# A change to a kernel

A Trainium2 kernel in raw Bass. Each change is traced through the code before it is run; then its result is given, and at the end why.

## The inputs

From the reference program:

~~~python
D_MODEL = 1024
BATCH = 1
SEQ = 256
DEPTH = 1
GRID_W = 64
NA_HEADS = 8
NA_HEAD_DIM = 64
NA_WIN_ROWS_MAX = 8
NA_WIN_COLS = 16
NA_WIDTH = NA_HEADS * NA_HEAD_DIM
MLA_HEADS = 8
MLA_Q_RANK = 256
MLA_KV_RANK = 128
MLA_NOPE_DIM = 64
MLA_ROPE_DIM = 32
MLA_V_DIM = 64
MLA_QK_DIM = MLA_NOPE_DIM + MLA_ROPE_DIM
MLA_WIDTH = MLA_HEADS * MLA_V_DIM
ROPE_THETA = 10000.0
ATTN_BLOCK = 128
IN_SPLITS = (NA_WIDTH, NA_WIDTH, NA_WIDTH, MLA_Q_RANK, MLA_KV_RANK, MLA_ROPE_DIM, D_MODEL, D_MODEL)
IN_COLS = 3 * NA_WIDTH + MLA_Q_RANK + MLA_KV_RANK + MLA_ROPE_DIM + 2 * D_MODEL
N_EXPERTS = 64
TOP_K = 8
N_GROUPS = 8
TOPK_GROUPS = 4
EXPERT_FF = 256
SHARED_FF = 256
ROUTED_SCALE = 2.5
MOE_CHUNK = 128
EPS = 1e-6
NEG_BIG = -1e30
DEPTH_2 = 2
CTX_LEN = 256
CHUNK = 128
A_HEADS = 4
A_HEAD_DIM = 128
A_W = A_HEADS * A_HEAD_DIM
B_GROUPS = 4
B_GROUP_DIM = 128
B_W = B_GROUPS * B_GROUP_DIM
AB_IN = 3 * A_W + 2 * B_W
AB_OUT = A_W + B_W
C_HEADS = 16
C_KV_HEADS = 4
C_HEAD_DIM = 64
def setup_inputs(seed=0):
    out = dict(first_inputs(seed))
    for name, value in second_inputs(seed + 1).items():
        if name != "x":
            out[name + "_2"] = value
    return out
def setup_inputs(seed=0):
    import zlib
    import numpy as np
    out = dict(_drawn_inputs(seed))
    spreads = {}
    factors = {'g_norm1': 8.0,
     'g_na_q': 8.0,
     'g_na_k': 8.0,
     'na_rpb': 8.0,
     'g_q_lat': 8.0,
     'w_uq': 3.748,
     'g_kv_lat': 8.0,
     'g_mla_q': 8.0,
     'g_mla_k': 8.0,
     'ctx_2': 4.189,
     'norm_g_2': 7.477,
     'ada_b_2': 3.0,
     'v_norm_g_2': 8.0,
     'spatial_b_2': 8.0,
     'sink_logit_2': 8.0,
     'final_g_2': 2.884}
    for name, (base, spread) in spreads.items():
        noise = np.random.default_rng([zlib.crc32(name.encode()), seed]).standard_normal(out[name].shape)
        drawn = base * np.exp(spread * noise) if base else spread * noise
        out[name] = __import__('jax').numpy.asarray(drawn.astype(out[name].dtype))
    for name, factor in factors.items():
        out[name] = (out[name] * factor).astype(out[name].dtype)
    return out
~~~

## The kernel

This version passes the check below. Parts that the changes do not touch are left out, as marked.

~~~python
from contextlib import ExitStack
import numpy as np
import concourse.bass as bass
from concourse import mybir
ALU = mybir.AluOpType
ACT = mybir.ActivationFunctionType
F32 = mybir.dt.float32
BF16 = mybir.dt.bfloat16
F32R = mybir.dt.float32r
I32 = mybir.dt.int32
U32 = mybir.dt.uint32
AXX = mybir.AxisListType.X
P = 128
D = 1024
KT = D // P
T = 256
TT = T // P
E = 64
# ... lines 19 to 22 left out
SLOTS = 64
ROUNDS = T // SLOTS
SLAB = 2048
# ... lines 26 to 29 left out
NONE = ROUNDS * E
GSTEP = 3 * (E + 1) + 1
# ... lines 32 to 48 left out
def slots_of(kind):
    at, out = 0, []
# ... lines 51 to 54 left out
UNITS = units()
UNIT_OF = {r: m for m, (_, ranks_of) in enumerate(UNITS) for r in ranks_of}
LAST = len(UNITS) - 1
# ... lines 58 to 85 left out
RUN = 5 * 31 + 64
# ... lines 87 to 93 left out
def offsets(widths):
    at, out = 0, {}
# ... lines 96 to 99 left out
C_AT, C_W = offsets(C_WIDTHS)
# ... lines 101 to 103 left out
def build(nc, x_d, ctx_d, consts_d, consts2_d, vecs_d, pos_d, rpb_d, spat_d, router_d, slabs_d, exp_d, out_d):
    with ExitStack() as ctx:
        def sb(name, shape, dt=F32):
            return ctx.enter_context(nc.sbuf_tensor(name, shape, dt))
        sems = {}
        def S(name):
            if name not in sems:
                sems[name] = ctx.enter_context(nc.semaphore(name))
            return sems[name]
        ring = sb("ring", [P, RING, SLAB])
        xT = sb("resid", [P, 2, KT, T])
# ... lines 115 to 122 stand in the diff
        mod2 = sb("mod2", [P, 48, 2])
        gs = sb("gs", [P, 8, 2])
# ... lines 125 to 130 stand in the diff
            if len(dims) == 2:
                v = v.rearrange("p (a b) -> p a b", a=dims[0])
            if len(dims) == 3:
                v = v.rearrange("p (a b c) -> p a b c", a=dims[0], b=dims[1])
            return v
        def cc(name, a=0, b=None):
            src, at = (cs, C_AT) if name in C_AT else (cs2, C2_AT)
            lo, hi = at[name]
            return src[:, lo + a:(hi if b is None else lo + b)]
# ... lines 140 to 156 left out
        pr = sb("pr", [P, 2, 1024])
# ... lines 158 to 189 stand in the diff
        small2 = pr[:, :, :].rearrange("p a b -> p (a b)")
        posx = small2[:, 0:2 * NONE + 2].rearrange("p (a b) -> p a b", a=2)
        gates = small2[:, 514:642].rearrange("p (a b) -> p a b", a=2)
        ranked = small2[:, 642:770].rearrange("p (a b) -> p a b", a=2)
        key_row = small2[0:64, 770:834]
        beaten = small2[0:64, 834:898]
        perm = small2[0:64, 898:962]
# ... lines 197 to 203 stand in the diff
        klist = small2[0:1, 1356:1356 + MORE + 2 * UN]
        clist = small2[0:1, 1392:1392 + MORE + 2 * UN]
# ... lines 206 to 221 left out
        pos1 = small[:, 1224:1352].rearrange("p (a b) -> p a b", a=2)
# ... lines 223 to 229 left out
        zT = ar(0, 4096, 16, 256)
        vtok = ar(4096, 1024, 2, 512)
        fa = ar(5120, 512, 2, 256)
# ... lines 233 to 236 left out
        spat = ar(11008 + C2_W + 512, 512, 4, 128)
# ... lines 238 to 244 left out
        with nc.sbuf_tensor("bias_room", [P, 8 * RUN + 1024], F32) as bias_room:
# ... lines 246 to 248 left out
        with nc.sbuf_tensor("yhalf", [P, 2, 1024], F32R) as yhalf:
            pass
        keys_room = sb("keys_room", [P, 2048])
# ... lines 252 to 257 stand in the diff
        uses = [0] * 8
        place = {}
        def full(eng, name):
            b, n = place[name]
            eng.wait_ge(psum_full[b], n + 1)
        def done(eng, name):
            b, n = place[name]
            eng.wait_ge(psum_done[b], n + 1)
        def bk(name):
            return bank[place[name][0]]
        def emptied(ins, name):
            ins.then_inc(psum_done[place[name][0]], 1)
# ... lines 270 to 275 left out
        slab_end = []
# ... lines 277 to 318 left out
        def _(pe):
            mmul = nc.tensor.matmul
            def open_group(name, b):
                if uses[b]:
                    pe.wait_ge(psum_done[b], uses[b])
                place[name] = (b, uses[b])
                uses[b] += 1
                return bank[b]
            def close_group(ins, name):
                ins.then_inc(psum_full[place[name][0]], 1)
# ... lines 329 to 340 left out
            def ada_slab(which, j):
# ... lines 342 to 348 left out
                at = 15 - r if which == "ada1" else 22 - 2 * r
                for kk in range(2):
# ... lines 351 to 353 left out
                    if kk == 1:
# ... lines 355 to 357 left out
                        else:
                            ada_reads[0] += 1
                            mm.then_inc(S("ada_read"), 1)
# ... lines 361 to 368 left out
            def side_sum(i):
                batch, r = ada_batch("ada1", SIDE[i])
                o = bk((batch, "quarters"))
                pe.wait_ge(S("ada_side"), i + 1)
# ... lines 373 to 432 left out
            def pair_of_heads(kind):
# ... lines 434 to 452 left out
                def turn(h):
                    pe.wait_ge(S(kind + "_probs"), h + 1)
                    for j in range(per):
                        name = (kind, "t", h, j)
                        o = open_group(name, 2 + h % 2 if per == 1 else (2, 3, 5)[(2 * h + j) % 3])
                        for kt in range(2):
                            for t in range(TT):
                                at = t * nk + (2 * j + kt) * P
# ... lines 461 to 707 left out
                    mm = nc.tensor.transpose(o[:, P * k:P * k + P], hT[:, 4 * g + k, 0:P], cc("ident"))
# ... lines 709 to 720 left out
            t_tiles("shg", ("shg", 0), 2, [0, 7], 256)
# ... lines 722 to 732 left out
            def shu_part(t, b, ks):
                o = open_group(("shu", t), b) if ks[0] == 0 else bk(("shu", t))
                for k in ks:
                    mm = mmul(o[:, 0:256], eight(nu)[:, k, t * P:(t + 1) * P], hT[:, k, 0:256], start=(k == 0), stop=(k == KT - 1))
# ... lines 737 to 780 stand in the diff
                for b in range(4):
# ... lines 782 to 801 left out
            def oabc(d, b):
# ... lines 803 to 812 left out
                    mm = mmul(o[:, 0:T], eight(n)[:, k, P * (d % 2):P * (d % 2) + P], y_c[:, k, :], start=(j == 0), stop=(j == KT - 1))
# ... lines 814 to 820 stand in the diff
            def tokens(o, at):
                mmul(o[:, 0:T], at[:, 0:P], cc("dft_l", 0, T), start=True, stop=False)
                return mmul(o[:, 0:T], at[:, P:2 * P], cc("dft_l", T, 2 * T), start=False, stop=True)
            def shared_sums(m):
                w, n = take_slab(("shd", 0))
# ... lines 826 to 834 stand in the diff
                    return
# ... lines 836 to 867 left out
                elif kind == "fa":
# ... lines 869 to 882 stand in the diff
            def context_steps(m, half):
                for n, (kind, i) in enumerate(AFTER_HALF.get((m, half), [])):
                    context_step(m, kind, i, 7 - n % 2)
            def unit(m):
# ... lines 887 to 911 stand in the diff
                                r = ranks_of[g]
                                mm = mmul(og[at:at + n_slots, 0:3], chosen[m % 2][:, t, at:at + n_slots], g3[:, t, 3 * r:3 * r + 3],
                                          start=(t == 0), stop=(t == 1))
                        close_group(mm, ("gate", m))
                    else:
                        close_group(mm, ("gu", m))
# ... lines 918 to 925 stand in the diff
# ... lines 926 to 928 left out
                for f in range(2):
                    nc.tensor.transpose(o[:, P * f:P * f + P], hid[:, P * f:P * f + P], cc("ident"))
# ... lines 931 to 938 stand in the diff
# ... lines 939 to 954 left out
            def more_tokens(m):
# ... lines 956 to 959 left out
                for half in range(2):
                    if half:
# ... lines 962 to 970 stand in the diff
                        mm = mmul(bank[6][64 * u:64 * u + 64, 0:3], chosen[0][:, t, 64 * u:64 * u + 64], gnow[:, t, u, :], start=(t == 0), stop=(t == 1))
                mm.then_inc(S("more_on_tensor"), 1)
                pe.wait_ge(S("more_on_scalar"), 6 * m + 2)
                for half in range(2):
                    w = [arrived(half, u) for u in range(UN)]
# ... lines 976 to 982 stand in the diff
                    nc.tensor.transpose(bank[6][:, P * f:P * f + P], hid[:, P * f:P * f + P], cc("ident"))
# ... lines 984 to 1017 left out
            for g in (0, 2, 1, 3):
                done(pe, ("sums", g))
                o = open_group(("ac", g), (5, 6, 7, 0)[g])
                for k in range(4):
                    at = 512 * (g % 2) + P * k
                    mm = nc.tensor.transpose(o[:, P * k:P * k + P], acc[:, g // 2, at:at + P], cc("ident"))
# ... lines 1024 to 1029 left out
            def z_tile(i, n):
                o = open_group(("z", i), 3 + i % 2)
                for k in range(KT):
                    mm = mmul(o[:, 0:T], eight(n)[:, k, (i % 2) * P:(i % 2 + 1) * P], hT[:, k, 0:T], start=(k == 0), stop=(k == KT - 1))
                close_group(mm, ("z", i))
# ... lines 1035 to 1041 stand in the diff
                close_group(tokens(o, fa[:, g % 2, :]), ("fb", g))
# ... lines 1043 to 1127 left out
        def _(sp):
            expert_of = {}
            def expert(r):
                if r >= E - UN:
                    return r - (E - UN)
                if r not in expert_of:
                    if not expert_of:
                        sp.wait_ge(S("ordered"), 1)
# ... lines 1136 to 1142 stand in the diff
            def load(n):
# ... lines 1144 to 1161 left out
                if n >= RING and slab_end[n - RING] == ("wo", 7):
                    done(sp, ("wo", 7))
                    sp.dma_start(first_slab, slabs_d[slabs_at["ab"] + 2].rearrange("p (k c) -> p k c", k=8)).then_inc(S("first_in"), 16)
# ... lines 1165 to 1191 left out
        def _(pool):
            g = nc.gpsimd
            g.memset(silc[:], 0.0).then_inc(S("silc_zero"), 1)
            g.memset(silc2[:], 0.0).then_inc(S("silc_zero"), 1)
# ... lines 1196 to 1220 left out
            def partial_sums(tag, side=0):
                lo, hi = T * side, T * side + T
                for k in range(1, KT - 1):
# ... lines 1224 to 1226 left out
                    g.tensor_tensor(hT[:, 0, lo:hi], hT[:, 0, lo:hi], hT[:, k, lo:hi], ALU.add).then_inc(S(tag + "_part"), 1)
            partial_sums("sq3c", side=1)
            pool.wait_ge(S("rstd_c"), 1)
            for k in range(KT):
                g.tensor_tensor(hT[:, k, T:2 * T], xT[:, 1, k, :], rstd[:, T:2 * T], ALU.mult).then_inc(S("h3c_scaled"), 1)
            partial_sums("sq2")
            g.memset(posx, -1.0).then_inc(S("moe_cleared"), 1)
            pool.wait_ge(S("x1"), 1)
            g.memset(gat3[:, 0:2 * GSTEP], 0.0).then_inc(S("moe_cleared"), 1)
            pool.dma_start(cs2, consts2_d).then_inc(S("const2_in"), 16)
            pool.dma_start(spat, spat_d).then_inc(S("const2_in"), 16)
# ... lines 1238 to 1240 left out
            for k in range(KT):
                g.tensor_scalar(gdiag[:, k, :], cc("ident"), vv("fg", k, k + 1), None, ALU.mult).then_inc(S("gain_diag"), 1)
            partial_sums("sq5")
        @block.scalar
        def _(act):
            a = nc.scalar
            steps = [0]
            def link(ins):
                steps[0] += 1
                ins.then_inc(S("act_step"), 1)
                act.wait_ge(S("act_step"), steps[0])
# ... lines 1252 to 1256 left out
            a.activation(silc2[:, :, 22:24], vv("c2").rearrange("p (a b) -> p a b", a=8), ACT.Silu).then_inc(S("silu_c"), 1)
            act.wait_ge(S("x_in"), 16)
            for k in range(KT):
                a.activation(hT[:, k, 0:256], xT[:, 0, k, :], ACT.Square).then_inc(S("sq1"), 1)
# ... lines 1261 to 1266 left out
            def root(n, src, tag, cols, parts=P):
                act.wait_ge(S(tag + "_ms"), n)
                a.activation(src[0:parts, 0:cols], src[0:parts, 0:cols], ACT.Sqrt).then_inc(S(tag + "_rt"), 1)
            root(1, rstd, "n1", 256)
            def square(tag, k, side=0):
                a.activation(hT[:, k, T * side:T * side + T], xT[:, side, k, :], ACT.Square).then_inc(S(tag), 1)
# ... lines 1273 to 1278 left out
            for i in range(4):
                ada_quarters(("first", i))
                if i == 3:
                    act.dma_start(cs[:, C_EARLY:C_W], consts_d[:, C_EARLY:C_W]).then_inc(S("const_in"), 16)
                    act.dma_start(stat[0:96, 0:256].bitcast(I32), pos_d).then_inc(S("const_in"), 16)
# ... lines 1284 to 1398 left out
            full(act, "rtT")
# ... lines 1400 to 1416 stand in the diff
                act.wait_ge(S("h3c_scaled"), k + 1)
                v = hT[:, k, T:2 * T]
                a.activation(v, v, ACT.Identity, bias=mod2[:, k, 1:2], scale=gs[:, k, 1:2]).then_inc(S("h3c"), 1)
# ... lines 1420 to 1430 stand in the diff
                    for k in range(KT):
# ... lines 1432 to 1439 left out
                elif kind == "z":
                    full(act, name)
# ... lines 1442 to 1448 stand in the diff
            def unit(m):
                for step in AFTER_HALF.get((m, 0), []):
                    context_out(*step)
                full(act, ("gu", m))
# ... lines 1453 to 1461 stand in the diff
                if m == V_UNIT:
                    root(1, bn_c[:, :, 13], "vc", 2)
                    load_table(ACT.Silu)
# ... lines 1465 to 1471 stand in the diff
                    act.wait_ge(S("more_on_tensor"), 7 * m + (c + 6))
# ... lines 1473 to 1480 stand in the diff
            more = act.value_load(more_i[0:1, 0:1], min_val=0, max_val=MORE // UN)
# ... lines 1482 to 1502 left out
            for i in range(16):
                at = (12, 4, 0, 8)[i // 4] + i % 4
# ... lines 1505 to 1562 left out
        def _(dve):
# ... lines 1564 to 1566 left out
            def link(ins):
                steps[0] += 1
                ins.then_inc(S("dve_step"), 1)
                dve.wait_ge(S("dve_step"), steps[0])
# ... lines 1571 to 1573 left out
            def bc(ap, *dims):
                return bass.AP(ap.tensor, ap.offset, [list(ap.ap[0])] + [list(d) for d in dims])
# ... lines 1576 to 1639 left out
            def weigh_slab(i):
# ... lines 1641 to 1643 left out
                at = side_sums[:, i, :]
# ... lines 1645 to 1649 left out
                last.then_inc(S("ada_side"), 1)
# ... lines 1651 to 1801 left out
            def residual(name, d, lo, hi, gate, src=None):
                at = xT[:, lo // T, d, lo % T:lo % T + hi - lo]
# ... lines 1804 to 1814 left out
            for k in range(KT):
# ... lines 1816 to 1827 stand in the diff
            link(v.tensor_tensor(sel, lg, bc(vv("ebias"), [0, 2], [1, 64]), ALU.add))
# ... lines 1829 to 1865 left out
            done(dve, "pos")
# ... lines 1867 to 1904 stand in the diff
            for t in range(2):
                full(dve, ("shu", t))
                done(dve, ("shg", t))
                emptied(v.tensor_tensor(shu[:, t, :], bk(("shu", t))[:, 0:256], shg[:, t, :], ALU.mult), ("shu", t))
            done(dve, ("shu", 0))
# ... lines 1910 to 1927 stand in the diff
                v.tensor_tensor(to[:, 1:P], src[:, 1:P], back, ALU.add)
                v.tensor_tensor(to[:, P + 1:2 * P], src[:, 1:P], back, ALU.subtract).then_inc(S(tag), 1)
            def context_out(kind, i):
                if kind == "fold":
                    ada(3)
                elif kind == "z" and i < 4:
# ... lines 1934 to 1940 stand in the diff
                    if i == 0:
# ... lines 1942 to 1963 left out
            def context_moments():
# ... lines 1965 to 1978 stand in the diff
                emptied(v.tensor_reduce(gcol, bk(("gate", m))[:, 0:3], AXX, ALU.add), ("gate", m))
# ... lines 1980 to 1991 left out
                v.tensor_copy(aT[:, :, :].rearrange("p a b -> p (a b)"), bk(("x", m))[:, 0:2 * P])
# ... lines 1993 to 1998 stand in the diff
                                           yhalf[:, 0, 512 * c:512 * c + 512].bitcast(F32), ALU.subtract)
# ... lines 2000 to 2035 left out
            def more_tokens(m):
                dve.wait_ge(S("more_done"), m + 1)
                for u in range(UN):
# ... lines 2039 to 2044 stand in the diff
                dve.wait_ge(S("more_on_tensor"), 7 * m + 3)
                v.tensor_reduce(gcol, bank[6][:, 0:3], AXX, ALU.add).then_inc(S("more_on_vector"), 1)
                dve.wait_ge(S("more_on_scalar"), 6 * m + 3)
# ... lines 2048 to 2052 left out
                v.tensor_copy(selT_more[:, :, :].rearrange("p a b -> p (a b)"), bank[6][:, 2 * P:4 * P]).then_inc(S("more_on_vector"), 1)
                for c in range(2):
                    dve.wait_ge(S("more_on_scalar"), 6 * m + (c + 4))
                    v.tensor_tensor(yrest[:, 512 * c:512 * c + 512], bank[6 + c][:, :], yparts_more[:, 0, 512 * c:512 * c + 512],
                                    ALU.subtract).then_inc(S("more_on_vector"), 1)
                dve.wait_ge(S("more_on_vector"), 7 * m + 6)
                dve.wait_ge(S("more_on_scalar"), 6 * m + 6)
                v.tensor_tensor(yparts_more[:, 2, :], yrest, yparts_more[:, 1, :], ALU.subtract).then_inc(S("more_on_vector"), 1)
# ... lines 2061 to 2092 left out
            for t in range(TT):
                v.tensor_scalar(vtok[:, t, :], vtok[:, t, :], bn[:, t, 12:13], bn[:, t, 13:14],
                                ALU.subtract, ALU.mult).then_inc(S("v_norm"), 1)
            for g in range(4):
# ... lines 2097 to 2103 stand in the diff
                emptied(v.tensor_tensor(zT[:, 4 + g, 0:T], zT[:, 4 + g, 0:T], bk(("fb", g))[:, 0:T], ALU.mult), ("fb", g))
# ... lines 2105 to 2117 left out
            for h in range(4):
                done(dve, ("z", 12 + h))
                v.tensor_tensor(zT[:, h, 0:T], zT[:, h, 0:T], zT[:, 8 + h, 0:T], ALU.mult).then_inc(S("y_a"), 1)
# ... lines 2121 to 2188 left out
        to, (lo, hi) = (c, C_AT[name]) if name in C_AT else (c2, C2_AT[name])
# ... lines 2190 to 2197 left out
    put("iota", np.tile(np.arange(P), (P, 1)))
# ... lines 2199 to 2223 left out
    for kind, ranks_of in UNITS:
        for g, _, _, n_slots in slots_of(kind):
# ... lines 2226 to 2232 left out
def kernel(**inputs):
# ... lines 2234 to 2266 left out
    part = dict(ada1=slab8(x["w_ada"][0]), ada2=np.concatenate([slab8(x["ada_w_2"][0]), slab8(x["ada_w_2"][1])]),
# ... lines 2268 to 2270 left out
                shg=slab8(x["w_sh_gate"][0]), shu=slab8(x["w_sh_up"][0]), shd=slabk(x["w_sh_down"][0], 2),
# ... lines 2272 to 2292 left out
~~~

## The check

Each version is built for the chip and then run in the instruction-level simulator with its race detector on. The run must end, and the outputs must be finite and agree with the reference within bounds. A version can fail by a data race, a semaphore race, a deadlock, NaN or inf, wrong values, a read of memory that it has not written, or a refusal by the build. The simulator fills memory that was never written with NaN and refuses most reads of bytes that still belong to an earlier tile. The race detector takes semaphore waits and drains, with what follows from them, as order. Queue order serves between TensorE's matmuls and transposes, except in the row-tile case below; on another engine it does not order a compute instruction's write after an earlier compute instruction's read, whatever the distance. It also counts as data races, when nothing orders them, two engines on one PSUM bank and 32-partition quadrant, reads included; two matmuls from different row tiles of one tiling mode into one bank and quadrant; and two Pool instructions in which different Q7 cores both read or both write the same 16 partitions, the cores being counted from each operand's start partition. A wait on an engine's compute instruction covers its earlier compute instructions. Most reads of SBUF or PSUM bytes last written under another tensor's name are refused, padding included.

## Change 1, to the kernel above

~~~diff
--- before.py
+++ after.py
@@ -115,8 +115,9 @@
         hT = sb("hT", [P, KT, 2 * T])
         cs = sb("cs", [P, C_W])
         ve = sb("ve", [P, V_W])
-        silc = sb("silc", [P, 8, 47])
-        silc2 = sb("silc2", [P, 8, 54])
+        conds = sb("conds", [P, 8 * 47 + 8 * 54])
+        silc = conds[:, 0:8 * 47].rearrange("p (a b) -> p a b", a=8)
+        silc2 = conds[:, 8 * 47:8 * 47 + 8 * 54].rearrange("p (a b) -> p a b", a=8)
         one_row = sb("one_row", [P, 47])
         quarters = sb("quarters", [P, 256])
         mod1 = sb("mod1", [P, 48])
@@ -125,6 +126,8 @@
         ones = sb("ones", [P, P])
         rstd = sb("rstd", [P, 512])
         stat = sb("stat", [P, 512])
+        with nc.sbuf_tensor("halves", [P, 2, 2, 1024], F32R) as halves:
+            pass
         arena = sb("arena", [P, ARENA])
         def ar(at, n, *dims, parts=P, lo=0):
             v = arena[lo:lo + parts, at:at + n]
@@ -158,32 +161,30 @@
         pT = sb("pT", [P, 2, 1024])
         att = sb("att", [P, 4, 8])
         small = pT[:, :, :].rearrange("p a b -> p (a b)")
-        hbf = arena[:, 0:3072].bitcast(BF16).rearrange("p (q t d) -> p q t d", q=3, t=2)
-        htok = ar(3072, 1024, 2, 512)
-        xg = ar(4096, 8 * 2 * SLOTS, 8, 2 * SLOTS)
-        chosen = [ar(5120 + 128 * n, 128).bitcast(BF16).rearrange("p (t s) -> p t s", t=2) for n in range(2)]
-        sgt = ar(5504, 256)
-        hid = ar(5760, 256)
-        aT = ar(6016, 256, 2, 128)
-        identb = ar(6400, 64).bitcast(BF16)
-        gcol = ar(6464, 1)
-        gnow = ar(6468, 6).bitcast(BF16).rearrange("p (t u q) -> p t u q", t=2, u=2)
-        yrest = ar(9952, 1024)
-        gat3 = ar(9552, GSTEP).bitcast(BF16)
+        xg3 = ar(4096, 3 * 1024, 3, 4, 256)
+        chosen = [rstd[:, 128 * n:128 * n + 128].bitcast(BF16).rearrange("p (t s) -> p t s", t=2) for n in range(2)]
+        sgt = conds[:, 0:256]
+        hid = conds[:, 256:512]
+        aT = conds[:, 512:768].rearrange("p (a b) -> p a b", a=2)
+        shu = ar(7168, 512, 2, 256)
+        yparts_more = ar(7680, 1536).bitcast(BF16).rearrange("p (q d) -> p q d", q=3)
+        selT_more = ar(9216, 128).bitcast(BF16).rearrange("p (t s) -> p t s", t=2)
+        acc = ar(7680, 2 * 1024, 2, 1024)
+        first_slab = ar(7680, SLAB, 8, 256)
+        gat3 = ar(9728, GSTEP).bitcast(BF16)
         g3 = gat3[:, 0:2 * GSTEP].rearrange("p (t c) -> p t c", t=2)
-        by_expert = ar(9940, 512, parts=64)
-        yparts_more = ar(7504, 1536).bitcast(BF16).rearrange("p (q d) -> p q d", q=3)
-        selT_more = ar(9040, 128).bitcast(BF16).rearrange("p (t s) -> p t s", t=2)
-        acc = ar(7504, 2 * 1024, 2, 1024)
-        first_slab = ar(7504, SLAB, 8, 256)
-        shg = ar(10484, 512, 2, 256)
-        shu = ar(6480, 512, 2, 256)
+        by_expert = ar(9928, 512, parts=64)
+        yrest = ar(9936, 1024)
+        shg = ar(10480, 512, 2, 256)
         y_c = pT[:, :, :].rearrange("p a (b t) -> p (a b) t", t=256)
-        vtok_c = ar(3072, 1024, 2, 512)
-        smt_c = ar(10484, 512, 2, 256)
-        bn_c = ar(10452, 32, 2, 16)
+        vtok_c = [ar(14336, 512), stat[:, :]]
+        smt_c = ar(10480, 512, 2, 256)
+        bn_c = ar(10444, 32, 2, 16)
+        def xg_of(m, kk):
+            return xg3[:, (2 * (m // 2) + kk // 4) % 3, kk % 4, P * (m % 2):P * (m % 2) + P]
         def fa_c(n):
             return hT[:, n % 2, 0:T]
+        folds_c = hT[:, 2:4, 0:T]
         folds = ar(6992, 512, 2, 256)
         def z_c(i):
             return (hT[:, 4 + i % 4, 0:T], y_c[:, 4 + i % 4, :], y_c[:, i % 4, :], hT[:, 4 + i % 4, 0:T])[i // 4]
@@ -197,7 +198,6 @@
         count_col = small2[0:64, 962:963]
         key_col = small2[0:64, 963:964]
         rank_col = small2[0:64, 964:965]
-        first2 = small2[:, 966:970].rearrange("p (a b) -> p a b", a=2)
         count_rank = small2[0:1, 970:1034]
         order = small2[0:1, 1034:1034 + E + 1].bitcast(I32)
         keys = small2[0:1, 1100:1100 + NONE]
@@ -252,6 +252,10 @@
         k2 = keys_room[:, 0:1024].rearrange("p (a b) -> p a b", a=2)
         v2 = keys_room[:, 1024:2048].rearrange("p (a b) -> p a b", a=4)
         selT = sb("selT", [P, 2, P], F32R)
+        picked = sb("picked", [P, 2, 2 * P], F32R)
+        identb = sb("identb", [P, P], BF16)[:, :]
+        gcol = sb("gcol", [P, 1])[:, :]
+        gnow = sb("gnow", [P, 2, 2, 3], BF16)
         bank = [ctx.enter_context(nc.psum_tensor(f"bank{b}", [P, 512], F32)) for b in range(8)]
         psum_full = [S(f"psum_full{b}") for b in range(8)]
         psum_done = [S(f"psum_done{b}") for b in range(8)]
@@ -737,44 +741,53 @@
                 if ks[-1] == KT - 1:
                     close_group(mm, ("shu", t))
             shu_part(0, 6, range(0, 4))
+            def turn_by_expert(name, src):
+                o = open_group(name, 2)
+                for t in range(TT):
+                    mm = nc.tensor.transpose(o[0:64, P * t:P * t + P], src[:, t, :], cc("ident"))
+                close_group(mm, name)
+            def sort_by_rank(name, of, a):
+                done(pe, of)
+                o = open_group(name, 7)
+                for t in range(TT):
+                    mm = mmul(o[:, 64 * t:64 * t + 64], by_expert[:, 256 * a + P * t:256 * a + P * t + P], perm, start=True, stop=True)
+                close_group(mm, name)
             pe.wait_ge(S("perm_made"), 1)
             o = open_group("order", 7)
             mmul(o[0:1, 0:64], cc("expert")[0:64, :], perm, start=True, stop=True)
             close_group(mmul(o[0:1, 64:128], count_col, perm, start=True, stop=True), "order")
+            turn_by_expert("slots_by_expert", pos1)
             shu_part(0, 6, range(4, KT))
+            sort_by_rank("slots_by_rank", "slots_by_expert", 0)
             shu_part(1, 5, range(KT))
             slab_end[nu] = ("shu", 1)
             pe.wait_ge(S("gates_made"), 1)
-            o = open_group("by_expert", 2)
-            for t in range(TT):
-                nc.tensor.transpose(o[0:64, P * t:P * t + P], pos1[:, t, :], cc("ident"))
-            for t in range(TT):
-                mm = nc.tensor.transpose(o[0:64, 256 + P * t:256 + P * t + P], gates[:, t, :], cc("ident"))
-            close_group(mm, "by_expert")
-            def gather(m, half):
-                o = open_group(("xg", m, half), 4)
-                if half == 0:
-                    pe.wait_ge(S("chosen_made"), m + 1)
-                if m == 0:
-                    done(pe, ("tk", half))
-                    done(pe, ("tk", 2 + half))
-                for d in range(4 * half, 4 * half + 4):
+            turn_by_expert("gates_by_expert", gates)
+            def gather(j, c):
+                name = ("xg", j, c)
+                o = open_group(name, 6 if j == 0 and c % 2 else 4)
+                if c == 0:
+                    pe.wait_ge(S("picked_made"), j + 1)
+                if j == 0:
+                    done(pe, ("tk", c // 2))
+                    done(pe, ("tk", 2 + c // 2))
+                n = P * min(2, LAST + 1 - 2 * j)
+                for d in (2 * c, 2 * c + 1):
                     for t in range(TT):
-                        for q in range(3):
-                            mm = mmul(o[:, P * (d % 4):P * (d % 4) + P], hbf[:, q, t, P * d:P * d + P],
-                                      chosen[m % 2][:, t, :], start=(t == 0 and q == 0), stop=(t == 1 and q == 2))
-                close_group(mm, ("xg", m, half))
+                        for q in range(2):
+                            mm = mmul(o[:, 256 * (d % 2):256 * (d % 2) + n], halves[:, q, t, P * d:P * d + P],
+                                      picked[:, t, 0:n], start=(t == 0 and q == 0), stop=(t == 1 and q == 1))
+                close_group(mm, name)
+            def gather_ahead(m, i):
+                if 2 * (m // 2 + 1) <= LAST:
+                    gather(m // 2 + 1, 2 * (m % 2) + i)
             gather(0, 0)
             for b in range(4):
                 open_group(("sums", b), b)
             gather(0, 1)
-            done(pe, "by_expert")
-            o = open_group("by_rank", 7)
-            for a in range(2):
-                for t in range(TT):
-                    mm = mmul(o[:, 128 * a + 64 * t:128 * a + 64 * t + 64], by_expert[:, 256 * a + P * t:256 * a + P * t + P], perm,
-                              start=True, stop=True)
-            close_group(mm, "by_rank")
+            gather(0, 2)
+            sort_by_rank("gates_by_rank", "gates_by_expert", 1)
+            gather(0, 3)
             def scatter(m, last=False):
                 done(pe, ("y", m, 0))
                 done(pe, ("y", m, 1))
@@ -814,7 +827,7 @@
                 close_group(mm, ("oabc", d))
                 if d % 2:
                     slab_end[n] = ("oabc", d)
-            def channels(o, n):
+            def channels(o, folds, n):
                 mmul(o[:, 0:P], folds[:, n % 2, 0:P], cc("dft_c", 0, P), start=True, stop=True)
                 mmul(o[:, P:2 * P], folds[:, n % 2, P:2 * P], cc("dft_c", P, 2 * P), start=True, stop=True)
                 return mmul(o[0:1, P:2 * P], folds[:, n % 2, P:P + 1], cc("dft_c", 0, P), start=True, stop=True)
@@ -826,9 +839,10 @@
                 pe.wait_ge(S("sh_act"), 1)
                 for b in range(4):
                     for f in range(2):
-                        mmul(bank[b][:, :], shu[:, f, P * (b // 2):P * (b // 2) + P],
+                        mm = mmul(bank[b][:, :], shu[:, f, P * (b // 2):P * (b // 2) + P],
                                   w[:, 1024 * f + 512 * (b % 2):1024 * f + 512 * (b % 2) + 512], start=False, stop=False)
-                slab_end[n] = ("xg", m + 1, 0)
+                mm.then_inc(S("shared_summed"), 1)
+                slab_end[n] = ("shared_summed", 1)
             def context_step(m, kind, i, b):
                 if kind == "fold":
                     ada_fold(3)
@@ -869,14 +883,14 @@
                     if i == 0:
                         pe.wait_ge(S("const2_in"), 32)
                     pe.wait_ge(S("folded_c"), i + 1)
-                    mm = channels(o, i)
+                    mm = channels(o, folds_c, i)
                 elif kind == "fb":
                     done(pe, ("fac", i))
                     mm = tokens(o, fa_c(i))
                 else:
                     pe.wait_ge(S("vc_norm"), 2)
                     for t in range(TT):
-                        mm = mmul(o[:, P * t:P * t + P], vtok_c[:, t, P * i:P * i + P], spat[:, i, :], start=True, stop=True)
+                        mm = mmul(o[:, P * t:P * t + P], vtok_c[t][:, P * i:P * i + P], spat[:, i, :], start=True, stop=True)
                 close_group(mm, (kind + "c", i))
                 if kind in ("z", "v") and i % 2 and (kind, i) != ("z", 1):
                     slab_end[held[kind]] = (kind + "c", i)
@@ -887,25 +901,26 @@
                 kind, ranks_of = UNITS[m]
                 parts = slots_of(kind)
                 o = open_group(("gu", m), 5)
-                done(pe, ("xg", m, 0))
-                done(pe, ("xg", m, 1))
                 for half in range(2):
                     w, ns = expert_slabs(m, half)
                     for k in range(KT // 2):
                         kk = KT // 2 * half + k
+                        if m % 2 == 0 and kk % 2 == 0:
+                            done(pe, ("xg", m // 2, kk // 2))
                         if k == 2:
                             mm.then_inc(S("gu_quarter"), 1)
                             for n in ns:
                                 first_end[n] = ("gu_quarter", 2 * m + half + 1)
                             second_halves(ns)
                         for g, _, at, n_slots in parts:
-                            mm = mmul(o[at:at + n_slots, :], xg[:, kk, at:at + n_slots], w[g][:, k, :], start=(kk == 0), stop=(kk == KT - 1))
+                            mm = mmul(o[at:at + n_slots, :], xg_of(m, kk)[:, at:at + n_slots], w[g][:, k, :], start=(kk == 0), stop=(kk == KT - 1))
                     if half == 0:
                         mm.then_inc(S("gu_half"), 1)
                         for n in ns:
                             slab_end[n] = ("gu_half", m + 1)
                         if m == 0:
-                            done(pe, "by_rank")
+                            done(pe, "gates_by_rank")
+                        pe.wait_ge(S("chosen_made"), m + 1)
                         og = open_group(("gate", m), 6)
                         for t in range(TT):
                             for g, _, at, n_slots in parts:
@@ -918,8 +933,7 @@
                         for n in ns:
                             slab_end[n] = ("gu", m)
                     context_steps(m, half)
-                if m < LAST:
-                    gather(m + 1, 0)
+                gather_ahead(m, 0)
                 if m:
                     scatter(m - 1)
                 o = open_group(("x", m), 6)
@@ -931,8 +945,7 @@
                 for t in range(TT):
                     mm = mmul(o[:, 2 * P + P * t:3 * P + P * t], chosen[m % 2][:, t, :], identb, start=True, stop=True)
                 close_group(mm, ("x", m))
-                if m < LAST:
-                    gather(m + 1, 1)
+                gather_ahead(m, 1)
                 done(pe, ("x", m))
                 w, ns = expert_slabs(m, 2)
                 for c in range(2):
@@ -962,9 +975,9 @@
                         pe.wait_ge(S("more_on_scalar"), 6 * m + 1)
                     for d in range(4 * half, 4 * half + 4):
                         for t in range(TT):
-                            for q in range(3):
-                                mm = mmul(bank[4][:, P * (d % 4):P * (d % 4) + P], hbf[:, q, t, P * d:P * d + P],
-                                          chosen[0][:, t, :], start=(t == 0 and q == 0), stop=(t == 1 and q == 2))
+                            for q in range(2):
+                                mm = mmul(bank[4][:, P * (d % 4):P * (d % 4) + P], halves[:, q, t, P * d:P * d + P],
+                                          picked[:, t, 0:P], start=(t == 0 and q == 0), stop=(t == 1 and q == 1))
                     mm.then_inc(S("more_on_tensor"), 1)
                 for t in range(TT):
                     for u in range(UN):
@@ -976,7 +989,7 @@
                     for k in range(KT // 2):
                         kk = KT // 2 * half + k
                         for u in range(UN):
-                            mm = mmul(bank[5][64 * u:64 * u + 64, :], xg[:, kk, 64 * u:64 * u + 64], w[u][:, k, :], start=(kk == 0), stop=(kk == KT - 1))
+                            mm = mmul(bank[5][64 * u:64 * u + 64, :], xg_of(0, kk)[:, 64 * u:64 * u + 64], w[u][:, k, :], start=(kk == 0), stop=(kk == KT - 1))
                 mm.then_inc(S("more_on_tensor"), 1)
                 pe.wait_ge(S("more_on_vector"), 7 * m + 3)
                 for f in range(2):
@@ -1035,7 +1048,7 @@
             def over_channels(g):
                 pe.wait_ge(S("folded"), g + 1)
                 o = open_group(("fa", g), 5 + g % 2)
-                close_group(channels(o, g), ("fa", g))
+                close_group(channels(o, folds, g), ("fa", g))
             def over_tokens(g):
                 done(pe, ("fa", g))
                 o = open_group(("fb", g), 0 if g % 2 else 7)
@@ -1136,7 +1149,7 @@
                     expert_of[r] = sp.value_load(order[0:1, r:r + 1], min_val=0, max_val=E - 1)
                 return expert_of[r]
             def given_back(end):
-                if end[0] in ("ada_read", "ada_side", "gu_half", "gu_quarter"):
+                if end[0] in ("ada_read", "ada_side", "gu_half", "gu_quarter", "shared_summed"):
                     sp.wait_ge(S(end[0]), end[1])
                 else:
                     full(sp, end)
@@ -1400,17 +1413,12 @@
             emptied(a.copy(rtS, bk("rtT")[:, 0:256]), "rtT")
             def first_part(gg):
                 full(act, ("tk", gg))
-                a.copy(hbf[:, 0, gg // 2, 512 * (gg % 2):512 * (gg % 2) + 512], bk(("tk", gg))[:, :]).then_inc(S("part_a"), 1)
-            def second_part(gg):
-                act.wait_ge(S("rest_a"), gg + 1)
-                a.copy(hbf[:, 1, gg // 2, 512 * (gg % 2):512 * (gg % 2) + 512], htok[:, gg % 2, :]).then_inc(S("part_b"), 1)
+                a.copy(halves[:, 0, gg // 2, 512 * (gg % 2):512 * (gg % 2) + 512], bk(("tk", gg))[:, :]).then_inc(S("part_a"), 1)
             first_part(0)
             first_part(1)
             full(act, "rt")
             emptied(a.activation(small[:, 0:128], bk("rt")[:, 0:128], ACT.Sigmoid), "rt")
             ada_quarters(3)
-            second_part(0)
-            second_part(1)
             first_part(2)
             first_part(3)
             for k in range(KT):
@@ -1420,11 +1428,13 @@
             for t in range(2):
                 full(act, ("shg", t))
                 emptied(a.activation(shg[:, t, :], bk(("shg", t))[:, 0:256], ACT.Silu), ("shg", t))
-            second_part(2)
-            second_part(3)
-            def gathered(m, half):
-                full(act, ("xg", m, half))
-                emptied(a.copy(xg[:, 4 * half:4 * half + 4, :].rearrange("p a b -> p (a b)"), bk(("xg", m, half))[:, :]), ("xg", m, half))
+            def gathered(j, c):
+                full(act, ("xg", j, c))
+                to = xg3[:, (2 * j + c // 2) % 3, 2 * (c % 2):2 * (c % 2) + 2, :]
+                if 2 * j == LAST:
+                    emptied(a.copy(to[:, :, 0:P], bk(("xg", j, c))[:, :].rearrange("p (a b) -> p a b", a=2)[:, :, 0:P]), ("xg", j, c))
+                else:
+                    emptied(a.copy(to.rearrange("p a b -> p (a b)"), bk(("xg", j, c))[:, :]), ("xg", j, c))
             def context_out(kind, i):
                 name = (kind + "c", i)
                 if kind == "squares":
@@ -1442,7 +1452,7 @@
                     emptied(a.activation(z_c(i), bk(name)[:, 0:T], ACT.Silu if i // 4 in (1, 3) else ACT.Copy), name)
                 elif kind == "v":
                     full(act, name)
-                    emptied(a.copy(vtok_c[:, i % 2, 256 * (i // 2):256 * (i // 2) + 256], bk(name)[:, 0:256]), name)
+                    emptied(a.copy(vtok_c[i % 2][:, 256 * (i // 2):256 * (i // 2) + 256], bk(name)[:, 0:256]), name)
                 elif kind == "fa":
                     full(act, name)
                     emptied(a.copy(fa_c(i), bk(name)[:, 0:T]), name)
@@ -1453,9 +1463,9 @@
                 a.activation(sgt, bk(("gu", m))[:, 0:FF], ACT.Silu).then_inc(S("silu_made"), 1)
                 for step in AFTER_HALF.get((m, 1), []):
                     context_out(*step)
-                if m < LAST:
-                    gathered(m + 1, 0)
-                    gathered(m + 1, 1)
+                if 2 * (m // 2 + 1) <= LAST:
+                    gathered(m // 2 + 1, 2 * (m % 2))
+                    gathered(m // 2 + 1, 2 * (m % 2) + 1)
                 for c in range(2):
                     full(act, ("y", m, c))
                     a.copy(yhalf[:, 0, 512 * c:512 * c + 512], bk(("y", m, c))[:, :]).then_inc(S("y1_made"), 1)
@@ -1465,7 +1475,7 @@
             def more_tokens(m):
                 for half in range(2):
                     act.wait_ge(S("more_on_tensor"), 7 * m + (half + 1))
-                    a.copy(xg[:, 4 * half:4 * half + 4, :].rearrange("p a b -> p (a b)"), bank[4][:, :]).then_inc(S("more_on_scalar"), 1)
+                    a.copy(xg3[:, half, :, 0:P], bank[4][:, :].rearrange("p (a b) -> p a b", a=4)).then_inc(S("more_on_scalar"), 1)
                 act.wait_ge(S("more_on_tensor"), 7 * m + 4)
                 a.activation(sgt, bank[5][:, 0:FF], ACT.Silu).then_inc(S("more_on_scalar"), 1)
                 for c in range(2):
@@ -1473,8 +1483,8 @@
                     a.copy(yparts_more[:, 0, 512 * c:512 * c + 512], bank[6 + c][:, :]).then_inc(S("more_on_scalar"), 1)
                 act.wait_ge(S("more_on_vector"), 7 * m + 6)
                 a.copy(yparts_more[:, 1, :], yrest).then_inc(S("more_on_scalar"), 1)
-            gathered(0, 0)
-            gathered(0, 1)
+            for c in range(4):
+                gathered(0, c)
             for m in range(LAST + 1):
                 unit(m)
             act.wait_ge(S("listed"), 1)
@@ -1816,12 +1826,8 @@
                 scale("h2", k)
             def rest_of(gg):
                 dve.wait_ge(S("part_a"), gg + 1)
-                v.tensor_tensor(htok[:, gg % 2, :], bk(("tk", gg))[:, :], hbf[:, 0, gg // 2, 512 * (gg % 2):512 * (gg % 2) + 512],
-                                ALU.subtract).then_inc(S("rest_a"), 1)
-            def third_part(gg):
-                dve.wait_ge(S("part_b"), gg + 1)
-                at = hbf[:, :, gg // 2, 512 * (gg % 2):512 * (gg % 2) + 512]
-                emptied(v.tensor_tensor(at[:, 2, :], htok[:, gg % 2, :], at[:, 1, :], ALU.subtract), ("tk", gg))
+                at = halves[:, :, gg // 2, 512 * (gg % 2):512 * (gg % 2) + 512]
+                emptied(v.tensor_tensor(at[:, 1, :], bk(("tk", gg))[:, :], at[:, 0, :].bitcast(F32), ALU.subtract), ("tk", gg))
             rest_of(0)
             rest_of(1)
             done(dve, "rt")
@@ -1867,38 +1873,47 @@
             link(v.tensor_scalar(beaten, key_row, key_col, None, ALU.is_gt))
             link(v.tensor_reduce(rank_col, beaten, AXX, ALU.add))
             v.tensor_scalar(perm, cc("iota", 0, 64)[0:64, :], rank_col, None, ALU.is_equal).then_inc(S("perm_made"), 1)
-            link(v.tensor_scalar(first2, pos1[:, :, 0:2], -1.0, None, ALU.add))
-            def choose(m):
+            def select(m, to):
                 kind, ranks_of = UNITS[m]
                 if kind == "X":
                     for r, at, n_slots in ((ranks_of[0], 0, 96), (ranks_of[1], 96, 32)):
                         src = ranked[:, :, r:r + 1]
-                        last = v.tensor_tensor(chosen[m % 2][:, :, at:at + n_slots], bc(cc("iota"), [0, 2], [1, n_slots]),
+                        last = v.tensor_tensor(to[:, :, at:at + n_slots], bc(cc("iota"), [0, 2], [1, n_slots]),
                                                bc(src, [src.ap[1][0], 2], [0, n_slots]), ALU.is_equal)
                 else:
                     G = len(ranks_of)
                     W = P // G
-                    src = ranked[:, :, ranks_of[0]:ranks_of[0] + G] if m else first2
-                    last = v.tensor_tensor(chosen[m % 2].rearrange("p t (g w) -> p t g w", g=G), bc(cc("iota"), [0, 2], [0, G], [1, W]),
+                    src = ranked[:, :, ranks_of[0]:ranks_of[0] + G]
+                    last = v.tensor_tensor(to.rearrange("p t (g w) -> p t g w", g=G), bc(cc("iota"), [0, 2], [0, G], [1, W]),
                                            bc(src, [src.ap[1][0], 2], [1, G], [0, W]), ALU.is_equal)
-                last.then_inc(S("chosen_made"), 1)
-            choose(0)
+                return last
+            def choose(m):
+                select(m, chosen[m % 2]).then_inc(S("chosen_made"), 1)
+            def pick(j):
+                if j:
+                    full(dve, ("xg", j - 1, 3))
+                for m in range(2 * j, min(2 * j + 2, LAST + 1)):
+                    last = select(m, picked[:, :, P * (m % 2):P * (m % 2) + P])
+                last.then_inc(S("picked_made"), 1)
             full(dve, "order")
             v.tensor_copy(order[0:1, 0:E], bk("order")[0:1, 0:64]).then_inc(S("ordered"), 1)
             emptied(v.tensor_copy(count_rank, bk("order")[0:1, 64:128]), "order")
-            for gg in (0, 1):
-                third_part(gg)
-                done(dve, ("tk", gg))
-                rest_of(gg + 2)
+            full(dve, "slots_by_expert")
+            emptied(v.tensor_copy(by_expert[:, 0:256], bk("slots_by_expert")[0:64, 0:256]), "slots_by_expert")
+            rest_of(2)
+            rest_of(3)
+            full(dve, "slots_by_rank")
+            emptied(v.tensor_scalar(ranked, bk("slots_by_rank")[:, 0:128].rearrange("p (a b) -> p a b", a=2), -1.0, None, ALU.add), "slots_by_rank")
+            done(dve, "slots_by_rank")
+            pick(0)
+            choose(0)
             link(v.tensor_reduce(den[:, 2:4], gates, AXX, ALU.add))
             link(v.reciprocal(den[:, 2:4], den[:, 2:4]))
             for t in range(TT):
                 last = v.tensor_scalar(gates[:, t, :], gates[:, t, :], den[:, 2 + t:3 + t], 2.5, ALU.mult, ALU.mult)
             last.then_inc(S("gates_made"), 1)
-            third_part(2)
-            third_part(3)
-            full(dve, "by_expert")
-            emptied(v.tensor_copy(by_expert, bk("by_expert")[0:64, :]), "by_expert")
+            full(dve, "gates_by_expert")
+            emptied(v.tensor_copy(by_expert[:, 256:512], bk("gates_by_expert")[0:64, 0:256]), "gates_by_expert")
             v.tensor_copy(identb, cc("ident")).then_inc(S("ident_made"), 1)
             def gate_part(q):
                 return g3[:, :, 0:3 * E].rearrange("p t (e q) -> p t e q", q=3)[:, :, :, q]
@@ -1910,18 +1925,18 @@
             done(dve, ("shu", 1))
             signal("sh_act")
             dve.wait_ge(S("moe_cleared"), 2)
-            full(dve, "by_rank")
-            link(v.tensor_scalar(ranked, bk("by_rank")[:, 0:128].rearrange("p (a b) -> p a b", a=2), -1.0, None, ALU.add))
-            by_rank = bk("by_rank")[:, 128:256].rearrange("p (a b) -> p a b", a=2)
+            full(dve, "gates_by_rank")
+            by_rank = bk("gates_by_rank")[:, 0:128].rearrange("p (a b) -> p a b", a=2)
             link(v.tensor_copy(gate_part(0), by_rank))
             link(v.tensor_tensor(gates, by_rank, gate_part(0), ALU.subtract))
             link(v.tensor_copy(gate_part(1), gates))
-            emptied(v.tensor_tensor(gate_part(2), gates, gate_part(1), ALU.subtract), "by_rank")
+            emptied(v.tensor_tensor(gate_part(2), gates, gate_part(1), ALU.subtract), "gates_by_rank")
             choose(1)
+            pick(1)
             def context_residual(d):
                 full(dve, ("oabc", d))
                 emptied(residual(("oabc", d), d, T, 2 * T, mod2[:, 16 + d, 1:2]), ("oabc", d))
-            def fold_tokens(src, n, tag):
+            def fold_tokens(folds, src, n, tag):
                 to = folds[:, n % 2, :]
                 back = bass.AP(src.tensor, src.offset + 255, [list(src.ap[0]), [-1, P - 1]])
                 v.tensor_copy(bc(to[:, 0:1], [P, 2]), bc(src[:, 0:1], [P, 2]))
@@ -1934,7 +1949,7 @@
                     done(dve, ("zc", i))
                     if i >= 2:
                         full(dve, ("fac", i - 2))
-                    fold_tokens(z_c(i), i, "folded_c")
+                    fold_tokens(folds_c, z_c(i), i, "folded_c")
                 elif kind == "sum":
                     mean("n4c", "sum4c", side=1)
                 elif kind == "norm":
@@ -1965,14 +1980,14 @@
                 for t in range(TT):
                     for s in range(2):
                         done(dve, ("vc", 2 * s + t))
-                    link(v.bn_stats(bn_c[:, t, 0:6], vtok_c[:, t, :]))
+                    link(v.bn_stats(bn_c[:, t, 0:6], vtok_c[t]))
                     link(v.bn_aggr(bn_c[:, t, 12:14], bn_c[:, t, 0:6]))
                 v.tensor_scalar(bn_c[:, :, 13], bn_c[:, :, 13], EPS, None, ALU.add).then_inc(S("vc_ms"), 1)
             def context_norm():
                 dve.wait_ge(S("vc_rt"), 1)
                 link(v.reciprocal(bn_c[:, :, 13], bn_c[:, :, 13]))
                 for t in range(TT):
-                    v.tensor_scalar(vtok_c[:, t, :], vtok_c[:, t, :], bn_c[:, t, 12:13], bn_c[:, t, 13:14],
+                    v.tensor_scalar(vtok_c[t], vtok_c[t], bn_c[:, t, 12:13], bn_c[:, t, 13:14],
                                     ALU.subtract, ALU.mult).then_inc(S("vc_norm"), 1)
             def unit(m):
                 full(dve, ("gate", m))
@@ -1993,6 +2008,8 @@
                 emptied(v.tensor_copy(selT[:, :, :].rearrange("p a b -> p (a b)"), bk(("x", m))[:, 2 * P:4 * P]), ("x", m))
                 if m + 2 <= LAST:
                     choose(m + 2)
+                if m % 2 and m + 3 <= LAST:
+                    pick((m + 3) // 2)
                 for c in range(2):
                     dve.wait_ge(S("y1_made"), 2 * m + (c + 1))
                     last = v.tensor_tensor(yhalf[:, 1, 512 * c:512 * c + 512], bk(("y", m, c))[:, :],
@@ -2039,6 +2056,7 @@
                     code = dve.value_load(codes[0:1, bass.ds(UN * m + u, 1)], min_val=0, max_val=NONE)
                     for t in range(TT):
                         v.tensor_scalar(chosen[0][:, t, SLOTS * u:SLOTS * u + SLOTS], cc("iota", 0, SLOTS), posx[:, t, bass.ds(code, 1)], None, ALU.is_equal)
+                        v.tensor_scalar(picked[:, t, SLOTS * u:SLOTS * u + SLOTS], cc("iota", 0, SLOTS), posx[:, t, bass.ds(code, 1)], None, ALU.is_equal)
                     r = dve.value_load(ranks[0:1, bass.ds(UN * m + u, 1)], min_val=0, max_val=E)
                     last = v.tensor_copy(gnow[:, :, u, :], g3[:, :, bass.ds(r * 3, 3)])
                 last.then_inc(S("more_on_vector"), 1)
@@ -2097,7 +2115,7 @@
                 done(dve, ("z", g))
                 if g >= 2:
                     full(dve, ("fa", g - 2))
-                fold_tokens(zT[:, 12 + g, 0:T], g, "folded")
+                fold_tokens(folds, zT[:, 12 + g, 0:T], g, "folded")
             def fourier(g):
                 full(dve, ("fb", g))
                 done(dve, ("z", 4 + g))
~~~

### Trace

**1. Hunks in order.**
- `silc`/`silc2` become views of `conds` (376 + 432 = 808 floats).
- `halves` (F32R, 4096 floats) is opened and closed just before `arena`.
- The arena map is redrawn: `xg3` 4096..7168, `shu` 7168..7680, `acc`/`first_slab` 7680..9728, `gat3` 9728..9924, `by_expert` 9928..10440, `bn_c` 10444..10476, `shg`/`smt_c` 10480..10992. `chosen` goes to `rstd`, `sgt`/`hid`/`aT` to `conds`, `vtok_c` to arena 14336 and `stat`, `folds_c` to `hT`.
- `first2` goes; `picked`, `identb`, `gcol` and `gnow` become tensors.
- PE: slot and gate transposes are split; `gather(j, c)` serves a pair of units on banks 4 and 6.
- `shared_summed` replaces an `xg` slab end.
- `unit` waits on `xg` every other k of even units, and on `chosen_made` before the gate.
- ACT: `second_part` goes; `gathered` follows the pairs.
- DVE: two F32R parts replace three bf16 parts; `select`, `choose`, `pick`; more tokens also write `picked`.

**2. Does `halves` share bytes under a wrong name?** It holds 2·2·1024·4 = 16384 bytes, the first 4096 floats of `arena`. Writers are `first_part` (`halves[:, 0, ...]`) and `rest_of` (`at[:, 1, :]`); readers are `gather`, `more_tokens` and `at[:, 0, :].bitcast(F32)`, all under `halves`. `htok` and the old `vtok_c` (3072..4096) have left that range. `zT` at 0..4096 belongs to the later layer. No printed arena view writes 0..4096 in between.

**3. Do the arena views collide?** `shu` ends at 7680, where `first_slab` starts; `first_slab` ends at 9728, where `gat3` starts (GSTEP = 196, ends 9924). `by_expert` ends at 10440, before `bn_c`. `folds` 6992..7504 does overlap `xg3` and `shu`, but now serves only `over_channels` and the token fold, after the units. `vtok_c[0]` at 14336 depends on ARENA and C2_W, which are left out.

**4. Can `sgt`/`hid`/`aT` destroy `silc2` while it is needed?** They cover `conds` 0..768. The first write is `sgt`, after `full(act, ("gu", 0))`, so every PE instruction before it has completed. `ada_quarters(3)` runs on ACT before that, so batch 3's slab products are already made; `ada_fold(3)` in a context step follows on quarters. The slab order is left out, but the printed lines show no later reader.

**5. `chosen` in `rstd` 0..256.** `choose(0)` follows the h2 scaling with many `link`s and waits between. The context side uses `rstd[:, T:2 * T]`. `choose(m + 2)` comes after `x` m is full, past the gate and selT reads of that buffer. Reads wait on `chosen_made` m+1: 1 for unit 0, 2 for unit 1, and `choose(1)` precedes DVE `unit(0)`.

**6. Is `ranked` ready for `pick(0)`?** `pos1` is complete before `perm_made`. PE transposes into bank 2; DVE copies to `by_expert[:, 0:256]`; `sort_by_rank` has `done(pe, of)`; DVE writes `ranked`, then `done(dve, "slots_by_rank")`. Unit 0 used `first2`, i.e. experts 0 and 1. `expert(r)` maps r ≥ 62 to r − 62, and unit 0's gates already came from its `ranks_of` in `g3`, so `ranked` at those ranks holds the same pair.

**7. Start-up banks.** `order` is on 7, `slots_by_expert` on 2, `slots_by_rank` on 7 after `order` is emptied. Then come `gates_by_expert` on 2, `gather(0,0)` on 4, the sums on 0..3, `gather(0,1)` on 6 once DVE empties `shu` 0, `gather(0,2)` on 4 after ACT's copy, `gates_by_rank` on 7 and `gather(0,3)` on 6. DVE empties `shu` 0 before it waits for `gates_by_rank`, and ACT's `gathered(0, c)` depends on no later DVE step, so no circle appears here.

**8. Does bank 2 close a circle with `tk`?** `open_group("slots_by_expert", 2)` waits for bank 2's earlier users, and DVE waits for `full(dve, "slots_by_expert")` before `rest_of(2)` and `rest_of(3)`. If `tk` 2 or 3 sat on bank 2, both would stop. `rest_of(0)` and `rest_of(1)` now empty `tk` 0 and 1 early, so those are harmless. The bank choice of `tk` is left out, so this stays an open risk without a finding.

**9. Pair gathers by hand.** Unit 0 issues `gather(1,0)`, `(1,1)`; unit 1 issues `(1,2)`, `(1,3)`; unit 2 begins pair 2. `picked_made` 2 comes from `pick(1)`, before DVE `unit(0)`, after `full(dve, ("xg", 0, 3))`, so the overwrite of `picked` is ordered. `pick(2)` runs in DVE `unit(1)` after `("xg", 1, 3)` is full. PE issues that gather after `x` 1 and before any `y`, needing only ACT's `gathered(1,2)`. At the end, m+3 ≤ LAST picks exactly the pairs whose first unit exists; a lone last unit gives n = 128, and ACT copies only `0:P`.

**10. `xg3` slots.** Pair 0 uses 0, 1; pair 1 uses 2, 0; pair 2 uses 1, 2. Slot 0 is refilled by ACT in `unit(1)` after `full(act, ("gu", 1))`, when pair 0's readers are finished. Slot 2 is refilled in `unit(3)` after gu 3. PE reads wait `done` for c = kk // 2 at kk = 0, 2, 4, 6 of each even unit; the odd unit inherits them. Output columns `256 * (d % 2)` match `2 * (c % 2)` in the copy.

**11. PSUM flags.** Each d runs four matmuls with `start` on the first, and finishes before the next region in that bank starts. The Trainium skill's PSUM page says `first_mm` clears bits over the bank, not data, so the finished 256 columns survive.

**12. Operands and precision.** Both gather operands are F32R; ACT and DVE write them directly, as `yhalf` and `selT` do. A rounded value plus its remainder keeps far more than one reduced part, and the selection is 0 or 1. Routing does not read `halves`.

**13. Slabs and folds.** `shared_summed` sits on the last of eight matmuls, and the TensorE page states that matmuls complete in program order; `given_back` knows the name. `folds_c` (`hT` 2..3) is apart from `fa_c` (0..1) and `z_c` (4..7); its reuse waits `full(dve, ("fac", i - 2))`. `stat` as `vtok_c[1]` has an early position-table use; any use during the units is left out.

**14. More tokens.** `picked` and `chosen[0]` are written before the same `more_on_vector` increment. PE reads `picked[:, t, 0:P]`, and ACT fills slots 0 and 1, which `xg_of(0, kk)` reads. Increment totals are unchanged.

**15. Weighing.** No printed line gives a certain fault. The riskiest new access is the refill of `xg3` slot 0, closed by `full(act, ("gu", m))`. The remaining risks are the hidden `tk` bank of step 8 (a hang) and the hidden uses of `stat` and arena 14336. The version is expected to pass.

Verdict before the run: it passes the check (chance of passing: 75 in 100).

### Result

The version passed the check. It also gave the right result on a Trainium2 chip.

## Why change 1 passed

A near version failed with a data race:

~~~text
RaceCondition: Single-core race (core 0)
WRITE(hT) without proper synchronization with prior op READ(hT) which is PE instruction #2968, but this WRITE is only synchronized with PE instructions through #2965.
Prior Instruction I-4221 :  PE Matmult out=[dt.float32@bank4_set:[[512, 128], [1, 256]]] in=[dt.float32@hT_set+1024:[[4096, 128], [1, 256]], dt.float32@ring_set+21120:[[22528, 128], [1, 128]]] start_tensor_calc=False stop_tensor_calc=False tile_size=(128, 128) tile_position=(0, 0) 
Current Instruction I-10080 : DVE TensorCopy wait:S[psum_done3]>=19 out=[dt.float32@hT_set+1024:[[4096, 128], [128, 2]]] in=[dt.float32@arena_set+3072:[[14848, 128], [128, 2]]] 
~~~

From that version to this one (the hunks that bear on the fault; 2 others are left out):

~~~diff
--- before.py
+++ after.py
@@ -185,5 +185,6 @@
         def fa_c(n):
             return hT[:, n % 2, 0:T]
-        folds = hT[:, 2:4, 0:T]
+        folds_c = hT[:, 2:4, 0:T]
+        folds = ar(6992, 512, 2, 256)
         def z_c(i):
             return (hT[:, 4 + i % 4, 0:T], y_c[:, 4 + i % 4, :], y_c[:, i % 4, :], hT[:, 4 + i % 4, 0:T])[i // 4]
@@ -827,5 +828,5 @@
                 if d % 2:
                     slab_end[n] = ("oabc", d)
-            def channels(o, n):
+            def channels(o, folds, n):
                 mmul(o[:, 0:P], folds[:, n % 2, 0:P], cc("dft_c", 0, P), start=True, stop=True)
                 mmul(o[:, P:2 * P], folds[:, n % 2, P:2 * P], cc("dft_c", P, 2 * P), start=True, stop=True)
@@ -1048,5 +1049,5 @@
                 pe.wait_ge(S("folded"), g + 1)
                 o = open_group(("fa", g), 5 + g % 2)
-                close_group(channels(o, g), ("fa", g))
+                close_group(channels(o, folds, g), ("fa", g))
             def over_tokens(g):
                 done(pe, ("fa", g))
@@ -1936,5 +1937,5 @@
                 full(dve, ("oabc", d))
                 emptied(residual(("oabc", d), d, T, 2 * T, mod2[:, 16 + d, 1:2]), ("oabc", d))
-            def fold_tokens(src, n, tag):
+            def fold_tokens(folds, src, n, tag):
                 to = folds[:, n % 2, :]
                 back = bass.AP(src.tensor, src.offset + 255, [list(src.ap[0]), [-1, P - 1]])
@@ -2115,5 +2116,5 @@
                 if g >= 2:
                     full(dve, ("fa", g - 2))
-                fold_tokens(zT[:, 12 + g, 0:T], g, "folded")
+                fold_tokens(folds, zT[:, 12 + g, 0:T], g, "folded")
             def fourier(g):
                 full(dve, ("fb", g))
~~~

`fold_tokens` is the easiest place to break. It now serves two places with different free memory. During the units, arena 6992..7504 overlaps `xg3` (to 7168) and `shu` (7168..7680), so the context folds use `folds_c = hT[:, 2:4, 0:T]`. In the later layer that runs `z_tile`, `hT` is still its moving operand, so those folds keep `folds = ar(6992, 512, 2, 256)`, clear of `zT`, `vtok` and `fa`.

The near version had one `folds` in `hT`. Its DVE copy reads `arena+3072`, which is `zT[:, 12, ...]`, the fold of g = 0. It writes `hT+1024`, which is `hT[:, 2, 0:T]`. `done(dve, ("z", g))` gave order through PE #2965 only. PE #2968 is the k = 2 matmul of an odd tile on bank4, likely the next one: ring offset 21120 is 640 into its slab, or 2·256 + 128. It reads the same bytes three instructions later. The rule comes from the check and message: a wait covers an engine's instructions only up to the one waited on. Passing `folds` explicitly keeps that later layer's fold off `hT`.

The trace in hindsight. The forecast was right. Step 3 comes nearest: "now serves only `over_channels` and the token fold, after the units". No step asks why that fold may not share `hT` with `folds_c`, the hazard the near version met.

Step 9 is false where it puts that gather "after `x` 1 and before any `y`": unit 0's `y` groups are already issued and waited on in `scatter(0)`. It precedes only unit 1's. Its conclusion stands.

Steps 3, 4, 8 and 13 left doubts on unprinted lines. The pass settles, for the simulator, that `tk` causes no hang and that `silc2`, `stat` and arena 14336 serve. The message's arena row of 14848 is 14336 + 512, so `vtok_c[0]` fits. Step 6's claim that unit 0 holds the same experts rested on inference.

To carry over. When one scratch view is moved and several phases use it, check every caller's phase separately: a wait for one matmul group does not free an operand that the next group, already issued, still reads.
